# A change to a kernel

A Trainium2 kernel in Tile. Each change is traced through the code before it is run; then its result is given, and at the end why.

## The inputs

From the reference program:

~~~python
D_MODEL = 1024
BATCH = 1
SEQ = 512
DEPTH = 1
HEAD_DIM = 64
N_DIFF_HEADS = (D_MODEL // 2) // (2 * HEAD_DIM)
N_DIL_HEADS = (D_MODEL // 2) // HEAD_DIM
DIFF_WIDTH = N_DIFF_HEADS * 2 * HEAD_DIM
DIL_WIDTH = N_DIL_HEADS * HEAD_DIM
MIX_WIDTH = DIFF_WIDTH + DIL_WIDTH
D_FF = 256 * ((8 * D_MODEL // 3 + 255) // 256)
DILATED_CONFIGS = ((128, 1), (512, 4), (2048, 16))
NUM_BUCKETS = 32
MAX_DISTANCE = 2048
N_BIAS_COLS = 2 * N_DIFF_HEADS + N_DIL_HEADS
Q_BLOCK = 128
EPS = 1e-6
kernel_name = 'hybrid_diffattn_dilated_macaron'
_drawn_inputs = setup_inputs
def setup_inputs(seed: int = 0) -> dict:
    key = jax.random.key(seed)
    ks = jax.random.split(key, 20)
    f32 = jnp.float32
    nrm = lambda k, shape, scale: jax.random.normal(k, shape, f32) * scale
    gain = lambda k, shape: 1.0 + 0.05 * jax.random.normal(k, shape, f32)
    return {
        'x': jax.random.normal(ks[0], (BATCH, SEQ, D_MODEL), f32),
        'ffn1_norm': gain(ks[1], (DEPTH, D_MODEL)),
        'ffn1_w_gate': nrm(ks[2], (DEPTH, D_MODEL, D_FF), D_MODEL ** -0.5),
        'ffn1_w_up': nrm(ks[3], (DEPTH, D_MODEL, D_FF), D_MODEL ** -0.5),
        'ffn1_w_down': nrm(ks[4], (DEPTH, D_FF, D_MODEL), D_FF ** -0.5),
        'mix_norm': gain(ks[5], (DEPTH, D_MODEL)),
        'w_in': nrm(ks[6], (DEPTH, D_MODEL, 3 * MIX_WIDTH), D_MODEL ** -0.5),
        'lambda_q1': nrm(ks[7], (DEPTH, HEAD_DIM), 0.1),
        'lambda_k1': nrm(ks[8], (DEPTH, HEAD_DIM), 0.1),
        'lambda_q2': nrm(ks[9], (DEPTH, HEAD_DIM), 0.1),
        'lambda_k2': nrm(ks[10], (DEPTH, HEAD_DIM), 0.1),
        'subln_gain': gain(ks[11], (DEPTH, 2 * HEAD_DIM)),
        'w_out': nrm(ks[12], (DEPTH, MIX_WIDTH, D_MODEL), MIX_WIDTH ** -0.5),
        'ffn2_norm': gain(ks[13], (DEPTH, D_MODEL)),
        'ffn2_w_gate': nrm(ks[14], (DEPTH, D_MODEL, D_FF), D_MODEL ** -0.5),
        'ffn2_w_up': nrm(ks[15], (DEPTH, D_MODEL, D_FF), D_MODEL ** -0.5),
        'ffn2_w_down': nrm(ks[16], (DEPTH, D_FF, D_MODEL), D_FF ** -0.5),
        'rel_bias': nrm(ks[17], (NUM_BUCKETS, N_BIAS_COLS), 0.3),
        'final_norm': gain(ks[18], (D_MODEL,)),
    }
def setup_inputs(seed=0):
    import zlib
    import numpy as np
    out = dict(_drawn_inputs(seed))
    spreads = {}
    factors = {'lambda_k1': 25.056,
     'lambda_q2': 27.944,
     'lambda_k2': 42.028,
     'ffn2_norm': 3.125,
     'lambda_q1': 8.0,
     'mix_norm': 3.91}
    for name, (base, spread) in spreads.items():
        noise = np.random.default_rng([zlib.crc32(name.encode()), seed]).standard_normal(out[name].shape)
        drawn = base * np.exp(spread * noise) if base else spread * noise
        out[name] = __import__('jax').numpy.asarray(drawn.astype(out[name].dtype))
    for name, factor in factors.items():
        out[name] = (out[name] * factor).astype(out[name].dtype)
    return out
~~~

## The kernel

This version passes the check below. Parts that the changes do not touch are left out, as marked.

~~~python
import heapq
import math
from contextlib import ExitStack
import numpy as np
import concourse.bacc as _bacc
import concourse.bass as bass
import concourse.tile as _tile
from concourse import mybir
from concourse._compat import with_exitstack
from concourse.bass_utils import run_bass_kernel_spmd as _run
from concourse.masks import make_identity
F32 = mybir.dt.float32
# ... lines 13 to 17 left out
P = 128
S = 512
# ... lines 20 to 24 left out
NQ = S // P
# ... lines 26 to 45 left out
HS = S // 2
# ... lines 47 to 67 left out
def tile_macaron(ctx: ExitStack, tc, xs, xT, wf, wgu1, wst1, wd1, wdg1, wqk, wv, wo, wgu2, wst2, wd2,
                 wdg2, lams, relb, onehot, addc, out):
    nc = tc.nc
    V, A, G, T = nc.vector, nc.scalar, nc.gpsimd, nc.tensor
    ctx.enter_context(tc.manual_schedule(engines={mybir.EngineType.PE}))
    cp = ctx.enter_context(tc.tile_pool(name="cp", bufs=1))
    sl = ctx.enter_context(tc.tile_pool(name="sl", bufs=1))
    tp = ctx.enter_context(tc.tile_pool(name="tp", bufs=2))
    wp = ctx.enter_context(tc.tile_pool(name="wp", bufs=3))
    sp = ctx.enter_context(tc.tile_pool(name="sp", bufs=4))
    pp = ctx.enter_context(tc.tile_pool(name="pp", bufs=4, space=PSUM))
    dp = ctx.enter_context(tc.tile_pool(name="dp", bufs=1, space=DRAM))
    def slot(i, nm, dt=F32):
        return sl.tile([P, S], dt, tag=f"slot{i}", name=nm)
    def mm_bank(nm):
        return pp.tile([P, S], F32, tag="mm", name=nm, bufs=4)
    cp.tile([P, 96], F32, tag="pad", name="pad")
    xh = [cp.tile([P, S], F32R, tag=f"xh{k}", name=f"xh{k}") for k in range(KD)]
    xl = [cp.tile([P, S], F32R, tag=f"xl{k}", name=f"xl{k}") for k in range(KD)]
    sq = cp.tile([P, S], F32, tag="sq", name="sq")
    ones_m = cp.tile([P, P], F32, tag="ones", name="ones_m")
    ident = cp.tile([P, P], F32, tag="ident", name="ident")
    x = [None] + [cp.tile([P, S], F32, tag=f"x{k}", name=f"x{k}")[:] for k in range(1, KD)]
    x0 = sp.tile([P, S + 4 * KD + 1], F32, tag="x0", name="x0", bufs=1)
    sm = x0[:, S:]
    x[0] = x0[:, :S]
    w_all = wp.tile([P, 6 * PLACE], F32R, tag="w", name="w", bufs=1)
# ... lines 95 to 100 left out
        raw = wp.tile([P, 1024], F32, tag="raw", name=f"raw_{nm}")
# ... lines 102 to 107 left out
        raw, h, l = load_w(src, nm, n, shift)
        split_w(raw, h, l, 0, n)
        return h, l
    def mm3(po, wh, wl, mh, ml, first, last, on=False):
        T.matmul(po, wh, mh, start=first, stop=False, skip_group_check=on)
        T.matmul(po, wh, ml, start=False, stop=False, skip_group_check=on)
        T.matmul(po, wl, mh, start=False, stop=last, skip_group_check=on)
    def gain(norm, k):
        return sm[:, norm * KD + k:norm * KD + k + 1]
    def split_x(k, norm, h, l, both=False):
        g = gain(norm, k)
        if both:
            A.activation(h[:, :256], x[k][:, :256], AF.Copy, scale=g)
            V.tensor_scalar_mul(h[:, 256:], x[k][:, 256:], g)
        else:
            A.activation(h[:], x[k], AF.Copy, scale=g)
        V.scalar_tensor_tensor(l[:], x[k], g, h[:].bitcast(F32), op0=ALU.mult, op1=ALU.subtract)
    def early_x(nm):
        return ([slot(28 + k, f"eh{nm}{k}", F32R) for k in range(KD)],
                [slot(36 + k, f"el{nm}{k}", F32R) for k in range(KD)])
    def square_x(k):
        if k == 0:
            A.activation(sq[:], x[k], AF.Square)
        else:
            t = tp.tile([P, S], F32, tag="ob", name=f"sqt{k}")
            A.activation(t[:], x[k], AF.Square)
            G.tensor_tensor(sq[:], sq[:], t[:], op=ALU.add)
    def rsqrt_steps(v, n, nm):
        yi = sp.tile([P, n], I32, tag=f"yi{n}", name=f"yi_{nm}", bufs=2)
        t = sp.tile([P, n], F32, tag=f"yt{n}", name=f"yt_{nm}", bufs=2)
# ... lines 138 to 151 left out
    def rstd(nm, res):
        def means():
            ps = pp.tile([P, S], F32, tag="t" if nm == "n3" else "s", name=f"st_{nm}", bufs=2)
# ... lines 155 to 157 left out
            v = sp.tile([P, NQ], F32, tag="nv", name=f"nv_{nm}", bufs=1)
            V.tensor_scalar_add(v[:], ps[:, :NQ], EPS)
            y = rsqrt_small(v[:], NQ, nm)
            col = res["col"] = sp.tile([P, NQ], F32, tag="rcol", name=f"rcol_{nm}", bufs=1)
            V.tensor_copy(col[:], y)
            dg = res["dg"] = tp.tile([P, S], F32, tag="ptb", name=f"dg_{nm}")
            for i in range(NQ):
                V.tensor_scalar_mul(dg[:, i * P:(i + 1) * P], ident[:], col[:, i:i + 1])
        def spread():
            pb = pp.tile([P, S], F32, tag="s", name=f"bc_{nm}", bufs=2)
            T.matmul(pb[:], ones_m[:], res["dg"][:], start=True, stop=True)
            bc = res["bc"] = cp.tile([P, S], F32, tag="rbc", name=f"rbc_{nm}")
            V.tensor_copy(bc[:], pb[:])
        return means, spread
    def ffn(wgu, wst, wd, wdg, n0, n1, norm, early, res, nm, hooks, ended, first=None,
# ... lines 173 to 176 left out
        def activated(j, t):
            h = ah[j] = slot(j, f"ah{nm}{j}", F32R)
            l = al[j] = slot(JF + j, f"al{nm}{j}", F32R)
# ... lines 180 to 186 left out
        def gate(j, pg, pu):
            t1 = tp.tile([P, S], F32, tag="ptb", name=f"t1{nm}{j}")
            if j < n0:
# ... lines 190 to 192 left out
                t2 = tp.tile([P, S], F32, tag="ob", name=f"t2{nm}{j}")
# ... lines 194 to 199 left out
        def normed_x(p):
            for k in (2 * p, 2 * p + 1):
                n = slot(8 + k, f"nx{nm}{k}")
                nx.append(n)
# ... lines 204 to 207 left out
        def t_places():
            rows = [tp.tile([P, 5 * HS], F32R, tag=f"pr{p % 2}", name=f"tt{nm}{p}")
                    for p in range(4)]
            more = tp.tile([P, 12 * HS], F32R, tag="tx", name=f"tx{nm}", bufs=1)
            tl.extend(t[:, :4 * HS] for t in rows)
            th.extend(more[:, 4 * p * HS:4 * (p + 1) * HS] for p in range(3))
            th.append([t[:, 4 * HS:] for t in rows])
        def t_sums(p, i, q):
# ... lines 216 to 218 left out
            u0, u1 = slice(0, HS), slice(HS, S)
# ... lines 220 to 225 left out
        def t_casts(p, i):
            t = nx[2 * p + i]
            u0, u1 = slice(0, HS), slice(HS, S)
# ... lines 229 to 233 left out
        def t_rests(p, i):
# ... lines 235 to 238 left out
            else:
                for q in range(2):
                    V.tensor_tensor(tl[p][:, i * S + q * HS:i * S + (q + 1) * HS],
                                    t[:, q * HS:(q + 1) * HS],
                                    th[p][2 * i + q].bitcast(F32), op=ALU.subtract)
        left, right = slice(0, HS), slice(HS, S)
# ... lines 245 to 253 left out
        for o in (SEVEN[i] for i in (0, 3, 1, 2, 4, 5, 6)):
            for u in pair:
                begin.setdefault(u, len(ops))
                ops.append((u, o))
                starts.append(now)
                now += STEP
        for u in units[2:]:
            begin[u] = len(ops)
            seven = LAST_SEVEN if last is not None and u == units[-1] else SEVEN
            for o in (("p",),) if u[0] == "p" else seven:
                ops.append((u, o))
                starts.append(now)
                now += PLAIN_STEP if u[0] == "p" else STEP
        starts.append(now)
# ... lines 268 to 281 left out
        def weight_sums(u):
# ... lines 283 to 285 left out
            for i, (a, b) in enumerate(((a21, a22), (a11, a21))):
                t = slot(sum_slots(u)[i], f"s{2 * i + 1}{nm}{'_'.join(map(str, u))}")
                nc.sync.dma_start(t[:], a)
                nc.gpsimd.dma_start(t[:], b, accum_op=ALU.add)
                sums[u].append(t)
        def load_first():
            g[n1] = {r: slot(i, f"g{r}{nm}{n1}") for r, i in enumerate(FIRST_GATES)}
            for u in pair:
                raws[u] = [wp.tile([P, 1024], F32, tag="raw", name=f"raw0{nm}{u[0]}")]
                nc.sync.dma_start(raws[u][0][:], rows(u)[0])
        def load_ends():
            t = wp.tile([P, 1024], F32, tag="raw", name=f"raw1{nm}")
            for i, u in enumerate(pair):
                e = t[:, i * 512:(i + 1) * 512]
                nc.sync.dma_start(e, rows(u)[1][:, 512:])
                raws[u].append(e)
        def load(u):
            raws[u] = []
            whole = [wd[u[1]]] if u[0] == "p" else [rows(u)[0], rows(u)[1][:, 512:]]
            for a in whole:
                t = wp.tile([P, 1024], F32, tag="raw", name=f"raw{len(raws[u])}{nm}{u[0]}")
                nc.sync.dma_start(t[:, :a.shape[-1]], a)
                raws[u].append(t)
# ... lines 309 to 316 left out
        def total(t):
            u, o = ops[t]
            r0 = raws[u][0]
            if o[0] == "s2":
                s2 = second[u] = tp.tile([P, S], F32, tag="ob", name=f"s2{nm}{t}")[:]
# ... lines 322 to 324 left out
        def high(t):
# ... lines 326 to 330 left out
            else:
                if not half:
                    h, l = w_place(ODD)
                    half.extend([(h[:, :512], l[:, :512]), (h[:, 512:], l[:, 512:])])
# ... lines 335 to 341 left out
        def moving(u, block):
# ... lines 343 to 348 left out
            c = slice(i * HS, (i + 1) * HS)
# ... lines 350 to 354 left out
        def put(time, f, *a):
            at(time, 0, f, *a)
# ... lines 357 to 368 left out
        def product(t):
            u, o = ops[t]
            h, l = made.pop(t)
            if o[0] == "p":
                m = u[1]
                po = mm_bank(f"pd{nm}{m}")
                for k in range(PLAIN):
                    c = slice(k * P, (k + 1) * P)
                    mm3(po[:], h[:, c], l[:, c], ah[k][:], al[k][:], k == 0, k == PLAIN - 1)
                put(starts[t + 1], stt, x[m], po[:], 0.5, x[m], ALU.add)
                return
            if t == begin[u]:
                made[u] = {}
                for b, tag in zip("wxyz", bank_tags(u)):
                    made[u][b] = pp.tile([P, S], F32, tag=tag, name=f"p{b}{u[0]}{nm}{t}",
                                         bufs=4 if tag == "mm" else 2)[:, :HS]
# ... lines 385 to 394 left out
            elif o[0] == "s2":
                at(starts[t + 1], -1, A.copy, banks["y"], banks["x"])
            elif u[0] == "d":
# ... lines 398 to 406 left out
        def pair_step(t, u, o, banks):
# ... lines 408 to 410 left out
            def silu(r, c, p, scale=1.0):
                if r not in g.setdefault(j, {}):
                    g[j][r] = tp.tile([P, S], F32, tag="ptb", name=f"g{r}{nm}{j}")
                A.activation(g[j][r][:, c], p, AF.Silu, scale=scale)
            if o == "s3":
                put(t, A.copy, p7, pz)
            elif u[0] == "g":
# ... lines 418 to 422 left out
                elif o == "s1":
                    put(t, add, res["bc"][:, right], py, p7)
                elif o == "a22":
                    put(t, add, p7, px, p7)
                    put(t + 2 * STEP * (j > n1), silu, 1, slice(0, S), res["bc"][:], -1.0)
                elif o == "s4":
                    put(t, silu, 0, right, py)
            else:
# ... lines 431 to 433 left out
                elif o == "s1":
                    put(t, add, sq[:, right], py, p7)
                elif o == "a22":
                    put(t, add, sq[:, left], px, p7)
                    put(t, stt, g1[:], sq[:], -1.0, g1[:], ALU.mult)
                elif o == "s4":
                    put(t, mul, g0[:, right], py, g0[:, right])
                    kept(j, t - STEP, t - 3 * STEP, t)
        def kept(j, t1, t0, t2):
# ... lines 443 to 450 left out
            if j < PLAIN:
                for r, t in ((1, t1), (0, t2)):
                    h = ah[j + r] = slot(j + r, f"ah{nm}{j + r}", F32R)
                    l = al[j + r] = slot(JF + j + r, f"al{nm}{j + r}", F32R)
                    parts(t + STEP, h[:], l[:], g[j][r][:])
                return
            places = [lambda n=n, i=i: slot(i, f"h{n}{nm}{j}", F32R)
# ... lines 458 to 498 left out
        def down_step(t, u, o, banks):
# ... lines 500 to 507 left out
            elif o == "a12":
                put(t, stt, x0_[:, left], pw, 0.5, x0_[:, left], ALU.add)
            elif o == "s1":
                put(t, stt, x1_[:, right], py, -0.5, x1_[:, right], ALU.add)
            elif o == "a22":
# ... lines 513 to 517 left out
            elif group == 1 and o in ("a22", "s4"):
                ended(m + (o == "a22"), t, put)
        def schedule():
            seen = {}
            for t, (u, o) in enumerate(ops):
# ... lines 523 to 526 left out
                else:
# ... lines 528 to 540 left out
                    if o[0] in ("s2", "s4"):
                        if u == pair[1] and o[0] == "s2":
                            at(starts[t] - 5 * STEP, 2.9, total, t)
                        elif t == begin["u", n1 + 2] + 2:
# ... lines 545 to 575 left out
        for j in range(j0, n1):
# ... lines 577 to 583 left out
            if j == 2 and first is not None:
                pg, pu = [pp.tile([P, S], F32, tag="t", name=f"p{c}{nm}2", bufs=2) for c in "gu"]
# ... lines 586 to 606 left out
            due.append((j, pg, pu))
# ... lines 608 to 612 left out
    few = sp.tile([P, 10], F32, tag="few", name="few", bufs=1)
# ... lines 614 to 616 left out
    warm = pp.tile([P, S], F32, tag="s", name="warm", bufs=2)
# ... lines 618 to 624 left out
    with tc.manual_schedule(engines={mybir.EngineType.DVE, mybir.EngineType.Activation}):
        for t in range(4):
            raw = wp.tile([P, 1024], F32, tag="raw", name=f"raw_f{t}")
            h, l = w_place()
            for kk in range(2):
# ... lines 630 to 634 left out
                pieces = [(0, 256), (256, 512)] if k == 0 else [(kk * 512, kk * 512 + 512)]
                for c0, c1 in pieces:
                    nc.sync.dma_start(raw[:, c0:c1], wf[t, :, c0:c1])
                split_x(k, 0, early[0][k], early[1][k], k == 0)
                for c0, c1 in pieces:
# ... lines 640 to 642 left out
                else:
                    sqts[k] = slot(4 + k, f"sqt{k}")
# ... lines 645 to 657 left out
    def bias_load():
        oh = tp.tile([P, 1280], F32, tag="pr0", name="oh")
        ohr = tp.tile([P, 1280], F32R, tag="pr0", name="ohr")
        rb, rbr = oh[:, RL:RL + 32], ohr[:, RL:RL + 16]
        ac = tp.tile([P, 1280], F32, tag="pr1", name="ac")
# ... lines 663 to 667 left out
        bias_in.extend([oh, ohr, rb, rbr, ac])
# ... lines 669 to 678 left out
    def bias_rows():
        oh, ohr, rb, rbr, ac = bias_in
        bv = tp.tile([P, 1280], F32, tag="pr1", name="bv")[:16, :RL]
        for c0 in (0, 320):
            pb = pp.tile([P, S], F32, tag="s", name=f"pbias{c0}", bufs=2)
# ... lines 684 to 688 left out
    def lam_steps():
# ... lines 690 to 692 left out
        ls = sp.tile([P, 2], F32, tag="lme", name="ls", bufs=1)
# ... lines 694 to 707 left out
    def strip(h, i):
        b = slot(8 + i, f"strip{h}")
# ... lines 710 to 716 left out
    def squared(m, t, put, mixer=False):
# ... lines 718 to 720 left out
        sqt = {}
        def square():
            sqt[0] = tp.tile([P, S], F32, tag="ptb", name=f"sqd{m}")
            A.activation(sqt[0][:], x[m], AF.Square)
        put(t + STEP, square)
        late = 2 if not mixer or m > 5 or m == 0 else 2 if m < 4 else 2
        put(t + late * STEP, lambda: V.tensor_tensor(sq[:], sq[:], sqt[0][:], op=ALU.add))
    def to_mixer(m, t, put):
        g = gain(1, m)
        put(t + STEP, lambda: A.activation(xh[m][:], x[m], AF.Copy, scale=g))
        squared(m, t, put, True)
        late = 2 if m > 5 or m < 2 else 2 if m < 4 else 8
        put(t + late * STEP, lambda: V.scalar_tensor_tensor(xl[m][:], x[m], g, xh[m][:].bitcast(F32),
                                                  op0=ALU.mult, op1=ALU.subtract))
    ffn(wgu1, wst1, wd1, wdg1, EARLY[0], PAIRED[0], 0, early, n1, "a", {(2, 3): spread}, to_mixer,
        firsts, (bias_load, bias_parts, bias_rows, lam_steps))
    plan = ["v0", "q0", "q1", "v1", "q2", "q3", "q4", "v2", "q5", "q6", "v3", "q7"]
    v_end = [8 * plan.index(f"v{u // 2}") + 8 for u in range(8)]
    at = {}
    def put(t, rank, f, *a):
        at.setdefault(t, []).append((rank, f, a))
    units, chunks = [], []
    held = {}
    def unit(src, nm, shift=0):
        units.append((src, nm, 1024, shift))
        return len(units) - 1
    loaded, ready, later = {}, {}, []
    def load(n):
        if n < len(units) and n not in loaded:
            loaded[n] = load_w(*units[n])
            ready[n] = loaded[n][1:]
    def high(n, c):
        raw, h, l = loaded[n]
        A.copy(h[:, c:c + 512], raw[:, c:c + 512])
    def low(n, c):
        raw, h, l = loaded[n]
        V.tensor_tensor(l[:, c:c + 512], raw[:, c:c + 512], h[:, c:c + 512].bitcast(F32),
                        op=ALU.subtract)
    def prep(n, now=False):
        if n >= len(units):
            return
        load(n)
        for c in (0, 512):
            if now:
                split_w(*loaded[n], c, c + 512)
            else:
                later.append((lambda c=c: high(n, c), lambda c=c: low(n, c)))
    def ahead(n):
        prep(n + 2)
# ... lines 770 to 776 stand in the diff
    TURN_AT, VALUES_AT, NEXT = (5, 7, 8), (7, 10), 4
    BLOCKS = (((0, 0), (1, 0), (1, 1)), ((2, 0), (3, 0), (2, 1), (3, 1)), ((2, 2), (3, 2), (3, 3)))
    TO = (0, 384, 896)
    def split_v(u, i, po, col, part):
# ... lines 781 to 793 stand in the diff
            A.activation(t[:, :, :HD], a, AF.Copy, scale=col)
        else:
            V.scalar_tensor_tensor(t[:, :, HD:], a, col, t[:, :, :HD].bitcast(F32),
                                   op0=ALU.mult, op1=ALU.subtract)
    def v_chunks(qr):
        vi, hf = qr // 2, qr % 2
        us = [unit(wv[qr, c], f"v{qr}{c}", WIDE) for c in range(2)]
        st = {}
        def chunk(c):
            i, kh = (c % 4, c // 4) if qr == 0 else (c // 2, c % 2)
            if c == 0:
                ahead(us[0])
            if kh == 0:
                st[i] = mm_bank(f"pv{qr}{i}")
            po = st[i][:, :256]
            wh, wl = ready[us[kh]]
            xs = slice(i * P, (i + 1) * P)
            if c == 0:
                T.matmul(po[:, :P], xh[0][:, xs], wh[:, :P], start=True, stop=True)
            for k in range(4 * kh, 4 * kh + 4):
                o = (k % 4) * 256
                T.matmul(po, xh[k][:, xs], wh[:, o:o + 256], start=k == 0, stop=False)
                T.matmul(po, xl[k][:, xs], wh[:, o:o + 256], start=False, stop=False)
                T.matmul(po, xh[k][:, xs], wl[:, o:o + 256], start=False, stop=k == KD - 1)
            if kh == 1:
                col = held["col"][:, i:i + 1]
                if vi == 1:
                    for j in range(2):
                        part = 2 * qr + j, i, po[:, j * P:(j + 1) * P], col
                        split_v(*part, 0)
                        put(8 * plan.index(f"v{qr}") + c + 1, 5.2, split_v, *part, 1)
                else:
                    if hf == 0:
                        vt[vi, i] = slot(vi * 4 + i, f"v{vi}{i}")
                    A.activation(vt[vi, i][:, hf * 256:hf * 256 + 256], po, AF.Copy, scale=col)
            if c == (3 if qr == 0 else 7):
                ahead(us[1])
        return [lambda c=c: chunk(c) for c in range(2 * NQ)]
    qk = {}
    lo, hi = slice(0, 64), slice(64, 128)
    def qk_chunks(u):
        us = [unit(wqk[u, hf], f"qk{u}{hf}") for hf in range(2)]
        st = {}
        def chunk(k):
            if k == 0:
                st["pq"] = mm_bank(f"pq{u}")
                st["pk"] = mm_bank(f"pk{u}")
            wh, wl = ahead(us[k // 4]) if k % 4 == 0 else ready[us[k // 4]]
            for c, pt in ((0, st["pq"]), (1, st["pk"])):
                o = (k % 4) * 256 + c * P
                mm3(pt[:], wh[:, o:o + P], wl[:, o:o + P], xh[k][:], xl[k][:],
                    k == 0, k == KD - 1)
        def tiles():
            b0 = 31 + (u % 2) * 6
            qk[u] = [slot(b0 + i, f"{n}{u}", F32R)
                     for i, n in enumerate(("q0", "q1", "k0", "k1", "l0", "l1"))]
            return qk[u]
        def scaled():
            tq = st["tq"] = slot(28, f"tq{u}")
            tk = st["tk"] = slot(30, f"tk{u}")
            V.scalar_tensor_tensor(tq[:], st["pq"][:], -(HD ** -0.5), held["bc"][:],
                                   op0=ALU.mult, op1=ALU.mult)
            V.tensor_tensor(tk[:], st["pk"][:], held["bc"][:], op=ALU.mult)
            return tq, tk
        def evac_q():
            q0, q1, k0, k1, l0, l1 = tiles()
            tq, tk = scaled()
            A.copy(k0[lo, :], tk[lo, :])
            A.copy(k1[hi, :], tk[hi, :])
            A.copy(q0[lo, :], tq[lo, :])
            A.copy(q1[hi, :], tq[hi, :])
        def evac_k():
            q0, q1, k0, k1, l0, l1 = qk[u]
            tq, tk = st["tq"], st["tk"]
            def other_half(t, a, b):
                nc.sync.dma_start(t[b, :].bitcast(F32), t[a, :].bitcast(F32))
            other_half(k0, lo, hi)
            other_half(k1, hi, lo)
            for a, b, kx, lx in ((lo, hi, k0, l0), (hi, lo, k1, l1)):
                V.tensor_tensor(lx[a, :], tk[a, :], kx[a, :].bitcast(F32), op=ALU.subtract)
                other_half(lx, a, b)
            for a, b, qx in ((lo, hi, q0), (hi, lo, q1)):
                V.tensor_tensor(qx[b, :], tq[a, :], qx[a, :].bitcast(F32), op=ALU.subtract)
        def evac_now():
            q0, q1, k0, k1, l0, l1 = tiles()
            tq, tk = scaled() if u != 7 else (st["tq"], st["tk"])
            for a, b, qx, kx, lx in ((lo, hi, q0, k0, l0), (hi, lo, q1, k1, l1)):
                A.copy(qx[a, :], tq[a, :])
                V.tensor_tensor(qx[b, :], tq[a, :], qx[a, :].bitcast(F32), op=ALU.subtract)
                A.copy(kx[a, :], tk[a, :])
                A.copy(kx[b, :], tk[a, :])
                V.tensor_tensor(lx[a, :], tk[a, :], kx[a, :].bitcast(F32), op=ALU.subtract)
            for a, b, lx in ((lo, hi, l0), (hi, lo, l1)):
# ... lines 887 to 893 stand in the diff
        elif u in SPREAD:
            def send(t, *places):
                for o, a in zip(places, (lo, hi)):
                    for b in (lo, hi):
                        nc.sync.dma_start(o[b, :].bitcast(F32), t[a, :].bitcast(F32))
            def cast_k():
                q0, q1, k0, k1, l0, l1 = tiles()
                t = st["kh"] = slot(0, f"kh{u}", F32R)
                A.copy(t[:], st["tk"][:])
                send(t, k0, k1)
            def low_k():
                q0, q1, k0, k1, l0, l1 = qk[u]
                t = slot(1, f"kl{u}", F32R)
                V.tensor_tensor(t[:], st["tk"][:], st["kh"][:].bitcast(F32), op=ALU.subtract)
                send(t, l0, l1)
            def cast_q(n):
                a = (lo, hi)[n]
                A.copy(qk[u][n][a, :], st["tq"][a, :])
            def low_q(n):
# ... lines 913 to 919 stand in the diff
                put(e + 2 + n, 6.7, cast_q, n)
                put(e + 4 + n, 11, low_q, n)
        else:
            put(e, 11, evac_q)
            put(e + 1, 11, evac_k)
# ... lines 925 to 932 stand in the diff
        n1 = whole["ps"] if p == 3 else t1
        u0, u1 = slice(0, HS), slice(HS, S)
        def less(a, b, c):
            V.tensor_tensor(a, b, c, op=ALU.subtract)
        def negative(a, b, c):
            V.scalar_tensor_tensor(a, b, -1.0, c, op0=ALU.mult, op1=ALU.subtract)
        steps = [lambda: less(t0[:, u0], t0[:, u0], t0[:, u1]),
                 lambda: less(t0[:, u1], n1[:, u1], t0[:, u1]),
                 lambda: negative(t1[:, u1], n1[:, u1], t0[:, u0]),
# ... lines 942 to 962 stand in the diff
            for f in steps:
                f()
            return high, rest
        return steps + [place] + [lambda i=i, f=f: f(i) for f in (high, rest) for i in range(2)]
    def turned(u):
        if u % 2:
            p, steps = u // 2, []
            if p < 3:
                put(TURN[p][0], 12.5, lambda: steps.extend(mixed_t(p)))
                for i, t in enumerate(TURN[p]):
                    put(t, 12.6, lambda i=i: steps[i]())
    def attention(u, s):
        diff = u < 4
        st = {}
        def begin():
            st["b"] = [strip(2 * u + m, (u % 2) * 2 + m) for m in range(2)]
            st["pr"] = [tp.tile([P, 1280], F32, tag=f"pr{m}", name=f"pr{u}{m}") for m in range(2)]
            t = sp.tile([P, 9, NQ], F32, tag="mx", name=f"small{u}", bufs=3)
            for i, n in enumerate(("mx", "ls", "rl")):
                st[n] = t[:, 2 * i:2 * i + 2, :]
            for i, n in enumerate(("cc", "cs", "ss")):
                st[n] = t[:, 6 + i, :]
        def score(m, i):
            q0, q1, k0, k1, l0, l1 = qk[u]
            qs, ks, ls = ((q0, k0, l0), (q1, k1, l1))[m]
            w = (i + 1) * P
            n = max(w, 256)
            ps = pp.tile([P, S], F32, tag="s", name=f"sc{u}{m}{i}", bufs=2)
            qi = slice(i * P, (i + 1) * P)
            T.matmul(ps[:, :n], qs[:, qi], ks[:, :n], start=True, stop=False)
            T.matmul(ps[:, :n], qs[:, qi], ls[:, :n], start=False, stop=True)
            pi = st["pr"][m][:, OFF[i]:OFF[i] + w]
            V.tensor_tensor_reduce(out=pi, in0=ps[:, :w], in1=st["b"][m][:, w - 1::-1],
                                   op0=ALU.add, op1=ALU.min, scale=1.0, scalar=3.0e38,
                                   accum_out=st["mx"][:, m, i:i + 1])
            A.activation(pi, pi, AF.Exp, scale=-1.0, bias=st["mx"][:, m, i:i + 1],
                         accum_out=st["ls"][:, m, i:i + 1])
        def combine(i):
            V.reciprocal(st["rl"][:, :, i:i + 1], st["ls"][:, :, i:i + 1])
            if diff:
                c = st["cc"][:, i:i + 1]
                V.scalar_tensor_tensor(c, st["ls"][:, 0, i:i + 1], nlam[:],
                                       st["rl"][:, 1, i:i + 1], op0=ALU.mult, op1=ALU.mult)
                ri = slice(OFF[i], OFF[i] + (i + 1) * P)
                p0, p1 = st["pr"]
                V.scalar_tensor_tensor(p0[:, ri], p1[:, ri], c, p0[:, ri],
                                       op0=ALU.mult, op1=ALU.add)
        def turn(m, i):
            w = (i + 1) * P
            pt = pp.tile([P, S], F32, tag="t", name=f"pt{u}{m}{i}", bufs=2)
            for k in range(i + 1):
                T.transpose(pt[:, k * P:(k + 1) * P],
                            st["pr"][m][:, OFF[i] + k * P:OFF[i] + (k + 1) * P], ident[:])
            ptb = tp.tile([P, S], F32, tag="ptb", name=f"ptb{u}{m}{i}", bufs=2)
            if (u, m, i) == (6, 1, NQ - 1):
                V.tensor_copy(ptb[:, :w], pt[:, :w])
            else:
                A.copy(ptb[:, :w], pt[:, :w])
            st["ptb", m, i] = ptb
        def values(m, i):
            if "po" not in st:
                st["po"] = mm_bank(f"po{u}")
                st["po3"] = st["po"][:].rearrange("p (i d) -> p i d", i=NQ)
# ... lines 1026 to 1032 stand in the diff
            ob_ = tp.tile([P, S], F32, tag="ob", name=f"ob{u}")
            ob = st["ob"] = ob_[:].rearrange("p (i d) -> p i d", i=NQ)
            if diff:
                V.tensor_scalar_mul(st["cs"][:], st["rl"][:, 0, :], kap[:])
                for i in range(NQ):
                    A.activation(ob[:, i, :], st["po3"][:, i, :], AF.Square,
                                 scale=st["cs"][:, i:i + 1], accum_out=st["ss"][:, i:i + 1])
        def mean():
            f = st["f"] = sp.tile([P, NQ, 1], F32, tag="f", name=f"f{u}", bufs=2)
            f2 = st["f2"] = f[:].rearrange("p i o -> p (i o)")
            ss = st["ss"]
            V.scalar_tensor_tensor(f2, ss[:], kap_top[:], st["cs"][:], op0=ALU.is_le, op1=ALU.mult)
            V.tensor_scalar(ss[:], ss[:], 1.0 / P, kap_eps[:], op0=ALU.mult, op1=ALU.add)
            st["y"], st["rs"] = rsqrt_steps(ss[:], NQ, f"a{u}")
        def scale(a=0, b=NQ):
            po3, ob = st["po3"][:, a:b], st["ob"][:, a:b]
            if diff:
                V.tensor_tensor(st["f2"], st["f2"], st["y"], op=ALU.mult)
                V.tensor_tensor(ob, po3, st["f"][:, a:b].to_broadcast([P, b - a, P]), op=ALU.mult)
            else:
                for m in range(2):
                    r = st["rl"][:, m, a:b].rearrange("p (i o) -> p i o", o=1)
                    V.tensor_tensor(ob[:, :, m * HD:(m + 1) * HD],
                                    po3[:, :, m * HD:(m + 1) * HD],
                                    r.to_broadcast([P, b - a, HD]), op=ALU.mult)
        def finish():
            ot = pp.tile([P, S], F32, tag="t", name=f"ot{u}", bufs=2)
            for i in range(NQ):
                T.transpose(ot[:, i * P:(i + 1) * P], st["ob"][:, i, :], ident[:])
            h = mh[u] = slot(12 + 2 * u, f"mh{u}", F32R)
            l = ml[u] = slot(13 + 2 * u, f"ml{u}", F32R)
            if diff:
                A.activation(h[:], ot[:], AF.Copy, scale=sub8[:])
            else:
                A.copy(h[:], ot[:])
            st["ot"] = ot
        def finish_whole():
            w = whole[u] = slot(WHOLE[u], f"mx{u}")
            if u == 7:
                whole["ps"] = st["ot"]
                return
            if u == 5:
                A.copy(w[:], st["ot"][:])
                return
            nc.gpsimd.dma_start(w[:], mh[u][:].bitcast(F32))
            nc.gpsimd.dma_start(w[:], ml[u][:].bitcast(F32), accum_op=ALU.add)
        def finish_low():
            h, l, ot = mh[u], ml[u], st["ot"]
            if diff:
# ... lines 1082 to 1085 left out
        def divide(m, i):
# ... lines 1087 to 1091 left out
            else:
                A.activation(pi, pi, AF.Copy, scale=r)
        def turn_parts(m, n):
            if "tx" not in st:
                st["tx"] = tp.tile([P, 12 * HS], F32R, tag="tx", name=f"tx{u}", bufs=1)
            pt = pp.tile([P, S], F32, tag="t", name=f"pt{u}{m}{n}", bufs=2)
# ... lines 1098 to 1102 left out
            h, l = [st["tx"][:, a + TO[n]:a + TO[n] + w] for a in (0, 1280)]
# ... lines 1104 to 1108 left out
        def values_parts(m, hh):
            if hh == 0:
                st["po", m] = mm_bank(f"po{u}{m}")
            last = 2 * hh + 1
            for k in range(last + 1):
                c = P if k == last else 0
                w = vt[u, k // 2][:, k % 2 * 256 + m * P:k % 2 * 256 + m * P + P]
                for q in range(2):
                    o = q * 1280 + TO[hh] + k * 256
                    T.matmul(st["po", m][:, hh * 256 + c:hh * 256 + 256], w,
                             st["tx"][:, o:o + 256 - c],
                             start=k == q == 0, stop=k == last and q == 1, skip_group_check=True)
        def join(m):
            if m == 0:
                whole[u] = slot(WHOLE[u], f"mx{u}")
            t = tp.tile([P, S], F32, tag="ob", name=f"lo{u}{m}")
            po = st["po", m]
            A.copy(t[lo, :], po[hi, :])
            V.tensor_tensor(whole[u][(lo, hi)[m], :], po[lo, :], t[lo, :], op=ALU.add)
        def joined_high():
            h = mh[u] = slot(12 + 2 * u, f"mh{u}", F32R)
            A.copy(h[:], whole[u][:])
        def joined_low():
            l = ml[u] = slot(13 + 2 * u, f"ml{u}", F32R)
# ... lines 1133 to 1135 left out
        if u in STACKED:
# ... lines 1137 to 1152 left out
        tv = max(s + (2 if quick else 5 if diff else 4), v_end[u])
        for i in range(NQ):
# ... lines 1155 to 1157 left out
            if diff:
# ... lines 1159 to 1166 left out
        if diff:
# ... lines 1168 to 1171 left out
        if quick:
            put(e - 1, 13, scale, 0, NQ - 1)
            put(e, 9, scale, NQ - 1, NQ)
        else:
            put(e, 7, scale)
# ... lines 1177 to 1187 left out
    WO = 3
# ... lines 1189 to 1213 left out
    with tc.manual_schedule(engines={mybir.EngineType.PE, mybir.EngineType.DVE,
                                     mybir.EngineType.Activation}):
        lows = []
        for t in range(max(len(chunks), max(at) + 1)):
# ... lines 1218 to 1228 left out
            if later:
                hi_, lo_ = later.pop(0)
                hi_()
                lows.append(lo_)
# ... lines 1233 to 1236 left out
    for i, m in enumerate((WO + 1, WO + 3)):
        a11, a12, a21, a22 = [wo[m + j // 2][:, j % 2 * 512:j % 2 * 512 + 512] for j in range(4)]
        for j, n, parts in ((0, "s3", (a11, a21)), (1, "s2", (a21, a22, a11)),
                            (2, "s1", (a21, a22)), (3, "s4", (a21, a22, a11, a12))):
            t = sums[m, n] = slot((32, 8)[i] + j, f"{n}wo{m}")
# ... lines 1242 to 1247 left out
    def put(t, f, *a):
        count[0] += 1
        evs.append((t, count[0], f, a))
    def load_pair(m):
        raws[m] = []
        for a in (wo[m], wo[m + 1][:, 512:]):
            t = wp.tile([P, 1024], F32, tag="raw", name=f"raw_wo{m}_{len(raws[m])}")
            nc.sync.dma_start(t[:, :a.shape[-1]], a)
            raws[m].append(t)
# ... lines 1257 to 1261 left out
    def piece_high(t):
        if not half:
            h, l = w_place(ODD)
            half.extend([(h[:, :512], l[:, :512]), (h[:, 512:], l[:, 512:])])
# ... lines 1266 to 1270 left out
    def product(t):
        m, (o, bank, block) = seq[t]
        h, l = made.pop(t)
        if o == "a11":
            tags = ("t", "s", "s", "t") if m == WO + 1 else ("mm",) * 4
            banks[m] = {n: pp.tile([P, S], F32, tag=g, name=f"pv{n}wo{m}",
                                   bufs=4 if g == "mm" else 2)[:, :HS]
                        for n, g in zip("wxyz", tags)}
        if t == 0:
            T.matmul(banks[m]["w"][:, :P], h[:, :P], mixed[0]["b11"][0][:, :P],
                     start=True, stop=False, skip_group_check=True)
        seeded = o not in ("a11", "s3")
        for p in range(4):
            c = slice(p * P, (p + 1) * P)
            mm3(banks[m][bank], h[:, c], l[:, c], *mixed[p][block], not seeded and p == 0, p == 3,
                seeded)
    def settle(t):
        m, (o, bank, _) = seq[t]
        ps = banks[m][bank]
        left, right = slice(0, HS), slice(HS, S)
        p7 = held["bc"][:, left]
        def add(k, c, f, a):
            V.scalar_tensor_tensor(x[k][:, c], a, f, x[k][:, c], op0=ALU.mult, op1=ALU.add)
        if o == "a11":
            A.copy(banks[m]["x"], ps)
        elif o == "s3":
            A.copy(p7, ps)
            add(m + 1, left, -1.0, p7)
            add(m + 1, right, -1.0, p7)
        elif o == "s2":
            A.copy(banks[m]["y"], ps)
        elif o == "a12":
            add(m, left, 1.0, ps)
        elif o == "s1":
            add(m + 1, right, -1.0, ps)
        elif o == "a22":
            add(m + 1, left, -1.0, ps)
        else:
            add(m, right, 1.0, ps)
    def early_high(k):
        A.activation(early[0][k][:], x[k], AF.Copy, scale=gain(2, k))
    def early_low(k):
        V.scalar_tensor_tensor(early[1][k][:], x[k], gain(2, k), early[0][k][:].bitcast(F32),
                               op0=ALU.mult, op1=ALU.subtract)
    def add_mixed(m):
        V.tensor_tensor(x[m], wo_ps[m][:], x[m], op=ALU.add)
    def third():
        wo_ps[WO] = mm_bank(f"pwo{WO}")
        wo_mm(WO, range(KD))
    def square(k):
# ... lines 1321 to 1327 stand in the diff
        V.tensor_tensor(sq[:], sq[:], sqt[k][:], op=ALU.add)
    wo3, last_t, sqt = wo_units[WO], [], {}
    load(wo3)
    load_pair(WO + 1)
    for m in range(WO):
        wo_mm(m, [KD - 1])
    put(-1.3, high, wo3, 0)
    put(-1.2, low, wo3, 0)
    put(-1.1, lambda: last_t.extend(mixed_t(3)))
    put(-0.65, piece_high, 0)
    put(-0.1, high, wo3, 512)
    put(-0.05, low, wo3, 512)
    put(0, piece_high, 1)
    put(0, third)
    put(0.1, piece_low, 0)
    put(0.5, piece_high, 2)
    put(0.6, piece_low, 1)
    put(1.0, piece_high, 3)
    put(1.1, lambda: last_t[0](0))
    put(1.2, lambda: last_t[0](1))
    put(1.3, piece_low, 2)
    put(1.4, lambda: last_t[1](0))
    put(1.5, lambda: last_t[1](1))
    put(2.1, piece_low, 3)
    for k, t, h, r, e, q in ((0, 3.5, 4.1, 4.7, 6.0, 0), (1, 4.2, 5.1, 7.2, 6.2, 9.3),
                             (2, 4.6, 6.6, 8.6, 16.5, 10.0), (3, 7.0, 9.7, 10.3, 16.6, 16.7)):
        put(t, add_mixed, k)
        put(h, early_high, k)
        put(r, square, k)
        put(e, early_low, k)
        if k:
            put(q, add_square, k)
    def early_raw(hf):
        raw = early_w[0, hf] = wp.tile([P, 1024], F32, tag="raw", name=f"raw_gub0_{hf}")
        nc.sync.dma_start(raw[:], wgu2[0, hf])
    def early_weights(hf, t):
        w = early_w[0, hf] = (early_w[0, hf], *w_place())
        for c in (0, 512):
            put(t + c / 900, A.copy, w[1][:, c:c + 512], w[0][:, c:c + 512])
            put(t + 2 + c / 900, V.tensor_tensor, w[2][:, c:c + 512], w[0][:, c:c + 512],
                w[1][:, c:c + 512].bitcast(F32), ALU.subtract)
    put(8.0, load_pair, WO + 3)
    for hf, t, u in ((0, 14.0, 19.2), (1, 17.0, 22.5)):
        put(t, early_raw, hf)
        put(u, early_weights, hf, u)
    start = [5.19 + 1.31 * i for i in range(len(seq) + 1)]
    for i, (m, (o, _, _)) in enumerate(seq):
        if i > 3:
            t = max(start[i // 2 * 2 - 4] if i > 5 else 5.2, start[i] - 4.1)
            put(t + 0.5 * (i % 2), piece_high, i)
            put(t + 0.7 + 0.5 * (i % 2), piece_low, i)
        put(start[i], product, i)
        put(start[i + 1] - 0.02, settle, i)
        if o in ("a22", "s4"):
            k, t = m + (o == "a22"), start[i + 1]
            put(t + 1.6, early_high, k)
            put(t + 2.2, square, k)
            put({5: 21.7, 4: 22.3, 7: 25.2, 6: 26}[k], early_low, k)
            put({5: 22.9, 4: 23.6, 7: 26.1, 6: 26.5}[k], add_square, k)
    with tc.manual_schedule(engines={mybir.EngineType.DVE, mybir.EngineType.Activation}):
        while evs:
# ... lines 1389 to 1395 stand in the diff
    def last(t, o, put):
        left, right = slice(0, HS), slice(HS, S)
        if o == "s3":
            fin["sq"] = [slot(4 + i, f"sql{i}") for i in range(2)]
        q6, q7 = fin["sq"]
        for name, n, q, c in (("a12", KD - 2, q6, left), ("a22", KD - 1, q7, left),
                              ("s1", KD - 1, q7, right), ("s4", KD - 2, q6, right)):
            if o == name:
                put(t, A.activation, q[:, c], x[n][:, c], AF.Square)
        if o == "s3":
            put(t, A.activation, root[:], eps[:], AF.Sqrt)
        elif o == "s1":
            put(t, final_means, 0)
        elif o == "s4":
            put(t, final_end)
    def final_means(hh):
        ps = pp.tile([P, S], F32, tag="mm", name=f"st_n4{hh}", bufs=4)
        n = NQ // 2
        for i in range(n):
            c = slice((hh * n + i) * P, (hh * n + i + 1) * P)
            for q, src in enumerate((sq, *fin["sq"])):
                T.matmul(ps[:, i:i + 1], src[:, c], ones_d[:, 0:1], start=q == 0, stop=q == 2)
        y = sp.tile([P, n], F32, tag="yt4", name=f"ly{hh}", bufs=2)
        t = sp.tile([P, n], F32, tag="mx", name=f"lt{hh}", bufs=3)
        A.activation(y[:], ps[:, :n], AF.Sqrt, bias=eps[:])
        V.reciprocal(y[:], y[:])
        V.scalar_tensor_tensor(t[:], y[:], -0.5, y[:], op0=ALU.mult, op1=ALU.mult)
        V.scalar_tensor_tensor(t[:], ps[:, :n], EPS, t[:], op0=ALU.add, op1=ALU.mult)
        V.scalar_tensor_tensor(y[:], t[:], 1.5, y[:], op0=ALU.add, op1=ALU.mult)
        dg = fin["dg", hh] = tp.tile([P, S], F32, tag="ptb", name=f"dgl{hh}")
        for i in range(n):
            V.tensor_scalar_mul(dg[:, i * P:(i + 1) * P], ident[:], y[:, i:i + 1])
    def final_spread(hh):
        pb = fin["pb", hh] = pp.tile([P, S], F32, tag="mm", name=f"bcl{hh}", bufs=4)
        T.matmul(pb[:, :HS], ones_m[:], fin["dg", hh][:, :HS], start=True, stop=True)
    def final_out(hh, pairs):
        c = slice(hh * HS, (hh + 1) * HS)
        pb = fin["pb", hh]
        for g2 in pairs:
            y = cp.tile([P, S], F32, tag=f"xh{hh * 4 + g2}", name=f"y{hh}{g2}")
            y2 = y[:].rearrange("p (m q) -> p m q", m=2)
            for j in range(2):
                m = 2 * g2 + j
                V.scalar_tensor_tensor(y2[:, j, :], x[m][:, c], sm[:, 3 * KD + m:3 * KD + m + 1],
                                       pb[:, :HS], op0=ALU.mult, op1=ALU.mult)
                if hh == 1 and g2 == KD // 2 - 1:
                    nc.sync.dma_start(out[m * P:(m + 1) * P, c], y2[:, j, :])
# ... lines 1443 to 1458 left out
_OUT_SHAPE = [D, S]
# ... lines 1460 to 1477 left out
def kernel(x, ffn1_norm, ffn1_w_gate, ffn1_w_up, ffn1_w_down, mix_norm, w_in,
# ... lines 1479 to 1537 left out
    args = [nc.dram_tensor(n + "_dram", arrays[n].shape, mybir.dt.from_np(arrays[n].dtype),
                           kind="ExternalInput").ap() for n in _INS]
    args.append(nc.dram_tensor("out_0_dram", _OUT_SHAPE, F32, kind="ExternalOutput").ap())
# ... lines 1541 to 1544 left out
~~~

## The check

Each version is built for the chip and then run in the instruction-level simulator with its race detector on. The run must end, and the outputs must be finite and agree with the reference within bounds. A version can fail by a data race, a semaphore race, a deadlock, NaN or inf, wrong values, a read of memory that it has not written, or a refusal by the build. The simulator fills memory that was never written with NaN and refuses most reads of bytes that still belong to an earlier tile. Tile gives a tile its slot at its first write; tiles of one tag take their slots in the order in which the code first writes them, while other ready work may be reordered; a deadlock over slots is found when the kernel is built.

## Change 1, to the kernel above

~~~diff
--- before.py
+++ after.py
@@ -770,7 +770,7 @@
         load(n + 3)
         return ready[n]
     vt = {}
-    STACKED = (4, 5)
+    STACKED = (4, 5, 6)
     SPREAD = (5, 6)
     SOONER = (2, 3)
     DIVS = ((1, 1, 1, 1), (1, 1, 1, 1))
@@ -781,13 +781,12 @@
         if u not in STACKED:
             if part:
                 return
-            if (u, i // 2) not in vt:
-                vt[6, i // 2] = vt[7, i // 2] = slot(4 + i // 2, f"v3{i}")
-            o = i % 2 * 256 + (u - 6) * P
-            A.activation(vt[u, i // 2][:, o:o + P], po, AF.Copy, scale=col)
+            if i == 0:
+                vt[u] = slot(2, f"v{u}")
+            A.activation(vt[u][:, i * P:(i + 1) * P], po, AF.Copy, scale=col)
             return
         if i % 2 == part == 0:
-            vt[u, i // 2] = slot(2 * u - 4 + i // 2, f"v{u}{i}", F32R)
+            vt[u, i // 2] = slot((4, 6, 4)[u - 4] + i // 2, f"v{u}{i}", F32R)
         t = vt[u, i // 2][:, i % 2 * 256:i % 2 * 256 + 256].rearrange("p (m c) -> p m c", m=2)
         a = po.rearrange("p (m c) -> p m c", m=2)
         if part == 0:
@@ -887,7 +886,7 @@
                 A.copy(lx[b, :], lx[a, :].bitcast(F32))
         e = 8 * plan.index(f"q{u}") + 7
         if u == 7:
-            put(e, 11, scaled)
+            put(e, 10.1 if u == 7 else 11, scaled)
             put(e + 1, 2.5, evac_now)
         elif u in DIRECT:
             put(e, 11, evac_now)
@@ -913,7 +912,7 @@
                 a, b = ((lo, hi), (hi, lo))[n]
                 V.tensor_tensor(qk[u][n][b, :], st["tq"][a, :], qk[u][n][a, :].bitcast(F32),
                                 op=ALU.subtract)
-            put(e, 11, scaled)
+            put(e, 10.1 if u == 7 else 11, scaled)
             put(e + 1, 6.7, cast_k)
             put(e + 2, 7, low_k)
             for n in range(2):
@@ -925,8 +924,8 @@
         return [lambda k=k: chunk(k) for k in range(KD)]
     mh, ml, whole, mixed = [None] * KD, [None] * KD, {}, [None] * 4
     WHOLE = (29, 43, 24, 25, 26, 27, 29, 43)
-    TURN = ((83, 84, 85, 86, 87, 87, 88, 88, 89), (88, 89, 90, 91, 92, 92, 93, 93, 94),
-            (93, 93, 94, 94, 95, 95, 95, 102, 102))
+    TURN = ((83, 84, 85, 86, 87, 87, 88, 88, 93), (88, 89, 90, 91, 96, 96, 97, 97, 98),
+            (96, 96, 97, 97, 98, 99, 100, 102, 103))
     def mixed_t(p):
         o = []
         t0, t1 = whole[2 * p], whole[2 * p + 1]
@@ -942,21 +941,24 @@
                  lambda: negative(t1[:, u0], t1[:, u1], n1[:, u0])]
         def place():
             if p == 0:
-                o.extend(slot(i, f"tm{i}", F32R)[:] for i in range(4))
-            elif p == 1:
-                t = tp.tile([P, 12 * HS], F32R, tag="tx", name="txm", bufs=1)
-                o.extend(t[:, i * S:(i + 1) * S] for i in range(4))
-            else:
-                o.extend(cp.tile([P, S], F32R, tag=f"{n}{2 * p - 4 + i}", name=f"tm{n}{p}{i}")[:]
+                o.extend(slot(i, f"tm{i}", F32R)[:] for i in (0, 1, 3))
+            else:
+                o.extend(cp.tile([P, S], F32R, tag=f"{n}{(4, 0, 2)[p - 1] + i}", name=f"tm{n}{p}{i}")[:]
                          for n in ("xh", "xl") for i in range(2))
             b = mixed[p] = {"b11": (mh[2 * p][:, u0], ml[2 * p][:, u0])}
             for n, u in (("b21", u0), ("b22", u1)):
                 b[n] = mh[2 * p + 1][:, u], ml[2 * p + 1][:, u]
+            if p:
+                pieces()
+        def pieces():
             for n, i, u in (("t1", 0, u0), ("t3", 0, u1), ("t4", 1, u0), ("t2", 1, u1)):
-                b[n] = o[i][:, u], o[2 + i][:, u]
+                mixed[p][n] = o[i][:, u], o[2 + i][:, u]
         def high(i):
             A.copy(o[i], (t0, t1)[i][:])
         def rest(i):
+            if p == 0 and i == 1:
+                o.append(slot(6, "tm6", F32R)[:])
+                pieces()
             V.tensor_tensor(o[2 + i], (t0, t1)[i][:], o[i].bitcast(F32), op=ALU.subtract)
         if p == 3:
             place()
@@ -1026,7 +1028,7 @@
             d0, dn = (0, P) if diff else (m * HD, HD)
             fo = (u % 4) * P
             for k in range(i + 1):
-                vk = vt[0, k][:, fo + d0:fo + d0 + dn] if diff else vt[u, k // 2][:, k % 2 * 256 + (u - 6) * P + d0:k % 2 * 256 + (u - 6) * P + d0 + dn]
+                vk = vt[0, k][:, fo + d0:fo + d0 + dn] if diff else vt[u][:, k * P + d0:k * P + d0 + dn]
                 T.matmul(st["po3"][:, i, d0:d0 + dn], st["ptb", m, i][:, k * P:(k + 1) * P], vk,
                          start=k == 0, stop=k == i)
         def squares():
@@ -1321,7 +1323,7 @@
         if k == 0:
             A.activation(sq[:], x[k], AF.Square)
         else:
-            sqt[k] = (slot(3 + k, f"sqt{k}") if k < 5 else
+            sqt[k] = (slot(2 if k == 3 else 3 + k, f"sqt{k}") if k < 5 else
                       tp.tile([P, S], F32, tag="ptb" if k == 7 else "ob", name=f"sqt{k}"))
             A.activation(sqt[k][:], x[k], AF.Square)
     def add_square(k):
@@ -1389,7 +1391,7 @@
             e = min(evs, key=lambda e: e[:2])
             evs.remove(e)
             e[2](*e[3])
-    for i in range(4):
+    for i in range(6):
         xh[i], xl[i] = [cp.tile([P, S], F32R, tag=f"{n}{i}", name=f"{n}b{i}") for n in ("xh", "xl")]
     G.memset(eps[:], EPS)
     fin = {}
~~~

### Trace

1. The hunks, in order.
 - `STACKED = (4, 5, 6)`: unit 6 joins the branch with `turn_parts`, `values_parts` and `join`, which uses tag `tx` and two `mm` banks.
 - `split_v`: unit 7 gets one tile `vt[7]` in slot 2; unit 6 gets F32R tiles in slots 4 and 5.
 - `put(e, 10.1 if u == 7 else 11, scaled)`, twice: a rank.
 - `TURN`: times of the nine steps of `mixed_t(0..2)`.
 - `place`, `pieces`, `rest`: p=0 uses slots 0, 1, 3 and later 6; p=1 moves from tag `tx` to xh4, xh5, xl4, xl5.
 - `values`: reads `vt[u][:, k * P + d0 ...]`.
 - `square`: k=3 moves from slot 6 to slot 2.
 - `range(6)`: new xh and xl tiles for indices 4 and 5 as well.

2. `split_v`, by hand. For qr=3, `i = c // 2` and `kh = c % 2`, so a split happens at c = 1, 3, 5, 7 with i = 0, 1, 2, 3. Parts are `2 * qr + j`, that is units 6 and 7. Unit 6: `(4, 6, 4)[2]` is 4. At i=0 part 0 makes `vt[6, 0]` in slot 4; at i=2 it makes `vt[6, 1]` in slot 5. At i=1 and 3 the tiles exist. For units 4 and 5 the tuple gives 4 and 6, as `2 * u - 4` did. The four pieces of each F32R tile are columns `i % 2 * 256` plus two groups of 128, high in 0..63 and low in 64..127. Part 0 writes the high halves, part 1, put at `80 + c + 1`, the low ones. The last is at t=88, and `v_end[6]` is 8*10+8 = 88.

3. Do the readers of unit 6 match? `values_parts` takes `vt[u, k // 2][:, k % 2 * 256 + m * P : ... + P]`. k=0 reads columns 0..127 or 128..255 of `vt[6, 0]`, k=3 reads 256.. of `vt[6, 1]`. Those are the written bytes. Both operands are F32R. Slots 4 and 5 were already taken for units 6 and 7 at the same chunks in the old code, so the handover from `vt[4, *]` is not moved. This closes.

4. Unit 7. Does `vt[7]` ever lose a column? At i=0 the tile is made, and i = 0..3 write columns 0..127 up to 384..511, all 512. `values` reads `k * P + d0`, width 64, with d0 = 0 or 64. k=3, m=1 reads 448..511. The caller's part 1 returns at once. Nothing else reads `vt[7, k]`: `values_parts` is for stacked units.

5. Who held slot 2 before? `vt[0, 2]`, read by the differential units 0..3 in `values`. The new first write is at t=81. Slot 0 gives a bound: `kh5` is first written there at e+1 with e = 8*8+7 = 71, so 72, and `vt[0, 0]` is read by every `values` call of unit 3, k=0 included. The last such call (i=3) reads `vt[0, 2]` too. The passing order has slot 0 handed over around 72, so slot 2 is free by 81. The old holder `tm2` of slot 2 is gone, since p=0 now takes 0, 1, 3. Closed.

6. `mixed_t(0)`. Steps: four sums, `place`, high 0, high 1, rest 0, rest 1: nine, matching tuples of nine. `o` has three entries at 87. `high` uses o[0], o[1]; `rest(0)` uses o[2]; `rest(1)` at 93 appends slot 6 as o[3], then calls `pieces`, then writes o[3]. Does anyone read `mixed[0]["t1"]` before 93? Printed `product(t)` reads it after the main loop; `place` itself sets only b entries. The index o[2 + i] in `pieces` needs four entries and has them. For p > 0 four are extended first and `pieces` runs from `place`. For p=3, `place()` runs first, then the steps. Closed.

7. Slot 6 at t=93: the earlier tile is `vt[5, 0]`, read by `values_parts` of unit 5. Unit 5's keys come with q5, which ends at 71, and v2 ends at 64. The exact puts of the stacked branch are left out. Twenty steps after q5 leave ample room, but the line is unseen.

8. p=1 in xh4, xh5, xl4, xl5. Last readers: q7's chunks, k=4 at 88+4 = 92 and k=5 at 93; v3 ended at 87. `place` and high 0 are at 96, so every PE read precedes the first new write in code order. p=2 uses xh0, xh1, first written at 99; p=3 uses xh2, xh3, after the loop. `(4, 0, 2)[p - 1]` keeps the three apart. In the second feed-forward, `xh[4]` would otherwise still name the old tile of tag `xh4`; `range(6)` makes fresh tiles for 0..5, and 6 and 7 were not displaced.

9. `tx` has one buffer. The old `txm` is gone and `tx6` takes its turn after `tx5`. Does `tx6` lie in the way of the later `txb`? Its reads are all in attention 6, before the loop ends. No extra space is asked: the shape 12*HS is the tag's own.

10. Slots 24 and 25: `WHOLE[2]`, `WHOLE[3]` are 24, 25, and `mh6`, `ml6` are also 24, 25. `mixed_t(1)` reads `whole[2]` and `whole[3]` last at 97 and 98 now, against 93 and 94. If `joined_high` of unit 6 were put before the ACT copy `high(0)` at 96, ACT would wait on its own later instruction, a cycle. Unit 6's values cannot end before its last low half at 88; two joins and the cast follow. The puts are left out, so this stays open. The moved times of `TURN[1]` are consistent with being chosen around it.

11. Slots 26 and 27: `whole[4]`, `whole[5]` against `mh7`, `ml7`. Rest 0 is at 102, rest 1 at 103 (was 102). Unit 7's `evac_now` is at e+1 = 96, so its scores start no earlier; four scores per head, turns and values come before `finish`. One step later for rest 1 is a small move; the finish line is not printed.

12. Slot 29: `mx6` by `join(0)` against `whole[0]`, last read by rest 0 at 88 rank 12.6. `join` follows the values, hence after the part at 88, and matmuls of both halves come between. `whole[1]` in slot 43 is read until 93, and `mx7` there is written only in `last_t`. `mixed_t(3)` finds `whole[6]` filled for both halves (lo, hi) by the two joins.

13. PSUM tag `mm`, four banks. From 88 pq7 and pk7 are live until `scaled` at 95; unit 6's po60 and po61 take `mm` banks too. Further banks are po7 and `wo_ps[0..2]`. Rank 10.1 leaves `scaled` at 95. Where `wo_mm` begins is left out, so a wait over banks cannot be excluded, nor shown.

14. `scaled` at 95 writes slots 28 and 30; tq6 was last read by `low_q(1)` at 79+5 = 84, and tk6 by `low_k` at 81. The second edited `put` has u in (5, 6) and still yields 11.

15. `square`: k = 1, 2, 3, 4 now give slots 4, 5, 2, 7. Slots 4 and 5 held v6, slot 2 held v7, all read before the last events. Slot 6 still holds `tm6` for `t2`, which the move avoids. sqt3 is written at 10.3 and added at 16.7.

16. Does `DIVS`, with two rows of four, still fit? Its use is left out; `divide(m, i)` has two m and four i, the same shape, but a unit index would overrun. No printed line decides.

17. Weighing: every printed new access has a writer under its new name and a freed place. The riskiest is `mh6` in slot 24 against `mixed_t(1)` at 96..98, with the `mm` banks next; both would be a deadlock at build. For slot 2, step 5's slot 0 handover closes it; for xh4, the chunk at 92 before 96. The forecast is a pass, with deadlock as the main alternative.

Verdict before the run: it passes the check (chance of passing: 66 in 100).

### Result

The version passed the check.

## Why change 1 passed

A near version deadlocked:

~~~text
DeadlockException: Deadlock detected!
Tile sqt3_6708 (needed by I-6709, InstActivation from kernel.py::1328) is waiting for a slot of tag 'slot6' of pool 'sl' (bufs=1); all of that tag's slots are held by tm6_6195.
Tile raw_gub0_1_6816 (needed by I-6817, InstDMACopy from kernel.py::1364) is waiting for a slot of tag 'raw' of pool 'wp' (bufs=3); all of that tag's slots are held by raw_gub0_0_6754, raw_wo6_0_6682, raw_wo6_1_6684.
If the tiles on a line above must be live at the same time, raise bufs= for their tag or give some of them another tag.
  line 1543, in kernel: with _tile.TileContext(nc) as tc:
~~~

From that version to this one:

~~~diff
--- before.py
+++ after.py
@@ -1324,5 +1324,5 @@
             A.activation(sq[:], x[k], AF.Square)
         else:
-            sqt[k] = (slot(3 + k, f"sqt{k}") if k < 5 else
+            sqt[k] = (slot(2 if k == 3 else 3 + k, f"sqt{k}") if k < 5 else
                       tp.tile([P, S], F32, tag="ptb" if k == 7 else "ob", name=f"sqt{k}"))
             A.activation(sqt[k][:], x[k], AF.Square)
~~~

The tight place is where `square(3)` writes. `rest(1)` for p = 0 now does `o.append(slot(6, "tm6", F32R)[:])`, and `pieces` makes it the low part of `t4` and `t2`, blocks that `product(t)` reads as `mixed[p][block]`. With `slot(3 + k, ...)`, k = 3 gives slot 6 too, and the event loop emits that `A.activation` at 10.3.

Activation is under `manual_schedule`, so its later instructions stay behind it. `start[7]` is 5.19 + 7 * 1.31 = 14.36, so `piece_high(7)` falls at 10.26 + 0.5 = 10.76. `sqt3` waits for `tm6`; the products still reading `tm6` wait for pieces queued behind `sqt3`. The message names the first half: `sqt3_6708` waits for `slot6`, held by `tm6_6195`. The second half is likely, since `seq` and the body of `piece_high` are left out. The second line fits: `raw_wo6_0` and `raw_wo6_1` would stay held if their pieces are never cut.

`slot(2 if k == 3 else 3 + k, ...)` moves the write to slot 2. Its previous holder is `vt[7]`, read only by unit 7's `values`, and `tm2` no longer exists. The deciding fact, that `tm6` still held `slot6` when `sqt3` needed it, is in the message.

On a chip. No chip run of this version is shown, and a pass in the simulator leaves that open.

The trace in hindsight. The forecast was right. Step 15 decided it: slot 6 still holds `tm6`, "which the move avoids". That clause is correct but brief; it does not follow `tm6` to its readers or order `square(3)` at 10.3 against `piece_high(7)` at 10.76. Step 17 put the greatest risk on `mh6` in slot 24 instead. Steps 7, 10, 11, 13 and 16 rested on left-out lines; step 5 also needs unit 5 outside `DIRECT`, whose definition is not printed. The pass settles the build doubts: slots 6, 24, 26 and 27 and the `mm` banks close no cycle, and `DIVS` does not break the build.

To carry over. When a change moves a long-lived tile into another slot, list every later tile of that slot and check that its first write, on a manually ordered engine, does not come ahead of work that the old tile's remaining readers need.
